# A change to a kernel

A Trainium2 kernel in raw Bass. Each change is traced through the code before it is run; then its result is given, and at the end why.

## The inputs

From the reference program:

~~~python
D_MODEL = 1024
BATCH = 1
SEQ = 1024
DEPTH = 2
GRID_W = 64
CTX_LEN = 256
N_MIXERS = 2
D_RNN = 1024
RG_HEADS = 8
RG_BLOCK = D_RNN // RG_HEADS
RG_CONV = 4
RG_C = 8.0
POOL_WINDOWS = (2, 4, 8, 16)
N_POOL_GROUPS = len(POOL_WINDOWS)
POOL_GROUP = D_MODEL // N_POOL_GROUPS
D_FF = 3 * D_MODEL
FFN_CONV = 3
N_MOD = 6
N_RG_LAYERS = (DEPTH + 1) // 2
N_POOL_LAYERS = DEPTH // 2
EPS = 1e-6
kernel_name = "hybrid_rglru_pool_dit_trunk"
_drawn_inputs = setup_inputs
def setup_inputs(seed: int = 0) -> dict:
    key = jax.random.key(seed)
    ks = iter(jax.random.split(key, 32))
    f32 = jnp.float32
    def nrm(shape, scale):
        return jax.random.normal(next(ks), shape, f32) * scale
    a0 = jax.random.uniform(next(ks), (N_RG_LAYERS, 2, D_RNN), f32, 0.9, 0.999)
    return {
        "x": nrm((BATCH, SEQ, D_MODEL), 1.0),
        "c": nrm((BATCH, D_MODEL), 1.0),
        "ctx": nrm((BATCH, CTX_LEN, D_MODEL), 1.0),
        "c_ctx": nrm((D_MODEL,), 1.0),
        "ada_w": nrm((DEPTH, D_MODEL, N_MOD * D_MODEL), 0.5 * D_MODEL ** -0.5),
        "ada_b": nrm((DEPTH, N_MOD * D_MODEL), 0.01),
        "norm_pre_mix": 1.0 + nrm((DEPTH, D_MODEL), 0.05),
        "norm_post_mix": 1.0 + nrm((DEPTH, D_MODEL), 0.05),
        "norm_pre_ffn": 1.0 + nrm((DEPTH, D_MODEL), 0.05),
        "norm_post_ffn": 1.0 + nrm((DEPTH, D_MODEL), 0.05),
        "rg_w_in": nrm((N_RG_LAYERS, D_MODEL, 2 * D_RNN), D_MODEL ** -0.5),
        "rg_conv_w": nrm((N_RG_LAYERS, RG_CONV, D_RNN), RG_CONV ** -0.5),
        "rg_conv_b": nrm((N_RG_LAYERS, D_RNN), 0.01),
        "rg_gate_a_w": nrm((N_RG_LAYERS, 2, RG_HEADS, RG_BLOCK, RG_BLOCK), RG_BLOCK ** -0.5),
        "rg_gate_a_b": nrm((N_RG_LAYERS, 2, D_RNN), 0.01),
        "rg_gate_x_w": nrm((N_RG_LAYERS, 2, RG_HEADS, RG_BLOCK, RG_BLOCK), RG_BLOCK ** -0.5),
        "rg_gate_x_b": nrm((N_RG_LAYERS, 2, D_RNN), 0.01),
        "rg_lambda": jnp.log(a0) - jnp.log1p(-a0),
        "rg_w_out": nrm((N_RG_LAYERS, D_RNN, D_MODEL), D_RNN ** -0.5),
        "pool_w": nrm((N_POOL_LAYERS, N_POOL_GROUPS, POOL_GROUP, POOL_GROUP), POOL_GROUP ** -0.5),
        "pool_b": nrm((N_POOL_LAYERS, D_MODEL), 0.01),
        "pool_scale": 1.0 + nrm((N_POOL_LAYERS, D_MODEL), 0.1),
        "ffn_w_up": nrm((DEPTH, D_MODEL, 2 * D_FF), D_MODEL ** -0.5),
        "ffn_conv_w": nrm((DEPTH, FFN_CONV, D_FF), FFN_CONV ** -0.5),
        "ffn_conv_b": nrm((DEPTH, D_FF), 0.01),
        "ffn_w_down": nrm((DEPTH, D_FF, D_MODEL), D_FF ** -0.5),
    }
def setup_inputs(seed=0):
    import zlib
    import numpy as np
    out = dict(_drawn_inputs(seed))
    spreads = {}
    factors = {'ctx': 4.244,
     'norm_post_mix': 2.679,
     'norm_post_ffn': 2.917,
     'rg_conv_b': 6.093,
     'rg_gate_a_b': 39.289,
     'rg_gate_x_b': 23.543,
     'pool_b': 8.0,
     'ffn_conv_b': 8.0}
    for name, (base, spread) in spreads.items():
        noise = np.random.default_rng([zlib.crc32(name.encode()), seed]).standard_normal(out[name].shape)
        drawn = base * np.exp(spread * noise) if base else spread * noise
        out[name] = __import__('jax').numpy.asarray(drawn.astype(out[name].dtype))
    for name, factor in factors.items():
        out[name] = (out[name] * factor).astype(out[name].dtype)
    return out
~~~

## The kernel

This version passes the check below. Parts that the changes do not touch are left out, as marked.

~~~python
from contextlib import ExitStack
import concourse.bass as bass
from concourse import mybir
P = 128
D = 1024
T = 1024
NC_ = 256
KT = D // P
HF = 512
NH = 8
FJ = 3 * D // P
GW = 64
# ... lines 13 to 38 left out
def build_trunk(nc, xT, ctxT, params, ada, wA, wB, wC, gatew, poolw, poolcnt, ident_in, outT):
    with ExitStack() as top:
# ... lines 41 to 55 left out
        rawC, S1, rawA = sb("rawC", [P, D]), sb("S1", [P, T]), sb("rawA", [P, D])
        Y = sb("Y", [P, KT, T])
# ... lines 58 to 60 left out
        S = [sb("S0", [P, T]), S1]
# ... lines 62 to 96 left out
        Ub, V, F_hi, t1, U2, So_hi, So_lo, E = overlay(
            112, ("Ub", [P, T + 2]), ("V", [P, T]), ("F_hi", [P, T], F32R), ("t1", [P, HF]), ("U2", [P, HF]),
            ("So_hi", [P, 3 * HF], F32R), ("So_lo", [P, 3 * HF], F32R), ("E", [P, KT, P]))
        So_raw, = overlay(134 + 1 / 128, ("So_raw", [P, 3 * HF]))
        acc1, = overlay(124 + 1 / 128, ("acc1", [P, T]))
        E_first, = overlay(128 + 1 / 128, ("E_first", [P, KT, P]))
# ... lines 103 to 110 left out
                 [T3_raw[:, k] for k in range(4)], [V[:, 0:HF], V[:, HF:T], acc1[:, 0:HF], acc1[:, HF:T]])
        OPS = {"11": (W_hi["A"], W_lo["A"], 0), "12": (W_hi["A"], W_lo["A"], HF),
               "S3": (W_hi["B"], W_lo["B"], 0), "22": (W_hi["B"], W_lo["B"], HF),
               "S1": (So_hi, So_lo, 0), "S2": (So_hi, So_lo, HF), "S4": (So_hi, So_lo, 2 * HF)}
        AGAINST = {"11": (H_hi[:, 0:4, 0:HF], H_lo[:, 0:4, 0:HF]), "12": (H_hi[:, 4:8, 0:HF], H_lo[:, 4:8, 0:HF]),
                   "S4": (H_hi[:, 4:8, HF:T], H_lo[:, 4:8, HF:T]), "22": (T_hi[3], T_lo[3]),
                   "S1": (T_hi[0], T_lo[0]), "S2": (T_hi[1], T_lo[1]), "S3": (T_hi[2], T_lo[2])}
        PE_ORDER = ("11", "12", "S4", "S1", "S2", "S3", "22")
        READY_ORDER = ("11", "12", "S1", "S2", "S4", "S3", "22")
        READY_FIRST = ("S4", "S1", "11", "12", "S2", "S3", "22")
        MADE_ORDER = ("S1", "S2", "S3", "S4")
        ADDED = ("u0", "u2", "u1_part", "u1", "u3", "v1", "v0")
        def step_at(L, j):
            return UP * L + (j - 1)
        def nth(order, name, t):
            return len(order) * t + (order.index(name) + 1 - len(order))
        def done_at(name, t):
            return nth(PE_ORDER, name, t)
        def ready_at(name, t, first=False):
            return nth(READY_FIRST if first else READY_ORDER, name, t)
        def unit_at(s, L, j=0):
            return N_STD + (2 * L + j if s == "A" else L)
        def raw_at(s, L, j=0):
            if isinstance(j, int) and j < 2:
# ... lines 135 to 141 stand in the diff
            return nth(ADDED, name, t)
        OUT = {"11": 2, "12": 3, "S4": 6, "S1": 7, "S2": 2, "S3": 3, "22": 2}
        ZT_hi, ZT_lo = overlay(("ZT_hi", [P, KT, T], F32R), ("ZT_lo", [P, KT, T], F32R))
        band, cnt1, edge = overlay(96, ("band", [P, BAND_AT[-1]], F32R), ("cnt1", [P, T]),
                                   ("edge", [P, len(WINDOWS), 2, GW]))
        pool_w, spare = overlay(128 + 1 / 128, ("pool_w", [P, 2, D]), ("spare", [P, 2 * D], F32R))
        cc, cnt_row = overlay(145 + 1 / 128, ("cc", [P, 3, len(WINDOWS) * KT]), ("cnt_row", [P, P]))
        cnt3, = overlay(120 + 1 / 128, ("cnt3", [P, T]))
        cnt = (raw["C"][:], cnt1[:], Ub[:, 0:T], cnt3[:])
        ps = top.enter_context(nc.psum_tensor("ps", [P, 8, 512], F32))
        AB01, AB23, AB45, AB67 = (ps[:, b:b + 2, :] for b in (0, 2, 4, 6))
        par_full, ctx_full, const_full = sem("par_full"), sem("ctx_full"), sem("const_full")
        x_full = [sem(f"x_full{q}") for q in range(4)]
        res_full = [sem(f"res_full{q}") for q in range(4)]
        ada_first_full = [sem(f"ada_first_full{q}") for q in range(4)]
        e_full, e1_full = sem("ada_full"), sem("ada_unit1_full")
        raw_full = {s: sem(f"raw_full_{s}") for s in "ABC"}
        w_hi = {s: sem(f"w_hi_{s}") for s in "ABC"}
        w_ready = {s: sem(f"w_ready_{s}") for s in "ABC"}
        made, op_hi, op_ready, op_done = sem("combined"), sem("op_hi"), sem("op_ready"), sem("op_done")
        t_raw, t_hi, t_lo, t4_lo = sem("t_raw"), sem("t_hi"), sem("t_lo"), sem("t4_lo")
        t1_made, up_added = sem("t1_made"), sem("up_added")
        x_saved = [sem(f"x_saved{q}") for q in range(2)]
        last_full, lastw_hi, lastw_ready = sem("last_w_full"), sem("last_w_hi"), sem("last_w_ready")
# ... lines 166 to 173 left out
        ada_out, ada_added, coef_ready = sem("ada_out"), sem("ada_added"), sem("coef_ready")
# ... lines 175 to 192 left out
        u_evac, tap_done, conv_a, conv_done = sem("u_evac"), sem("tap_done"), sem("conv_a"), sem("conv_done")
        gelu_done, f_mul, f_hi, f_ready = sem("gelu_done"), sem("f_mul"), sem("f_hi"), sem("f_ready")
        d_done, d_added, d_copied = sem("d_done"), sem("d_added"), sem("d_copied")
# ... lines 196 to 207 left out
        def flat(banks):
            return banks.rearrange("p a b -> p (a b)")
# ... lines 210 to 258 left out
        def _(sp_):
# ... lines 260 to 270 left out
            def load_unit(e):
                if isinstance(e, int) and e < 4:
                    sp_.wait_ge(red_made, 4 * NH + (0, 0, 2, 1)[e])
                else:
                    sp_.wait_ge(red_made, 4 * NH + e - 2)
                    if isinstance(e, int) and e == 4:
                        sp_.wait_ge(ada_out, NH + 3)
                dst, full = (E_first, e1_full) if isinstance(e, int) and e in (1, 3) else (E, e_full)
                sp_.dma_start(dst[:], ada[48 + e].rearrange("p (k m) -> p k m", k=KT)).then_inc(full, 16)
# ... lines 280 to 289 left out
            for q in range(4):
                load_x(q, Y, x_full)
# ... lines 292 to 300 left out
            sp_.wait_ge(ada_out, 1)
# ... lines 302 to 311 left out
            with sp_.Fori(1, NH - 1) as hd:
# ... lines 313 to 323 left out
            for n in range(NH + 2, N_STD + 1):
                load_raw("A", n)
                load_raw("B", n)
                if n == NH + 4:
# ... lines 328 to 330 left out
                    load_unit(1)
                    load_unit(0)
# ... lines 333 to 350 left out
            def load_up(L, j):
                n = N_STD - REPEATED + FJ * L + j
                first = isinstance(j, int) and j == 2
                if first:
                    sp_.wait_ge(w_ready["A"], unit_at("A", L, 1) + 1)
                else:
                    sp_.wait_ge(made, made_at("S4", step_at(L, j - 1)))
                    if isinstance(j, int) and j == 3:
                        sp_.wait_ge(op_ready, ready_at("12", step_at(L, 2), True))
                sp_.dma_start(raw["A"][:], wA[n]).then_inc(raw_full["A"], 16)
                if first:
                    sp_.wait_ge(w_ready["B"], unit_at("B", L) + 1)
                else:
                    sp_.wait_ge(op_ready, ready_at("22", step_at(L, j - 1)))
                sp_.dma_start(raw["B"][:], wB[n]).then_inc(raw_full["B"], 16)
            def load_down(L, j):
                sp_.wait_ge(d_done, 8 * (FJ * L + j))
                sp_.dma_start(raw["C"][:], wC[FJ * L + j]).then_inc(raw_full["C"], 16)
            def ffn_loads(L, j):
                load_down(L, j - 1)
                if L == 0:
                    load_unit(2 * j)
                    load_unit(2 * j + 1)
                if not (isinstance(j, int) and j > FJ - 3):
                    load_up(L, j + 2)
            def ffn(L):
                save_x(2 * L, 0)
                if L == 0:
                    load_unit(3)
                    load_unit(2)
                save_x(2 * L, 1)
# ... lines 382 to 389 stand in the diff
                sp_.dma_start(raw["B"][:], wC[FJ * L + FJ - 1]).then_inc(last_full, 16)
                ffn_loads(L, FJ - 1)
                reload_x(L)
            ffn(0)
            sp_.wait_ge(ada_out, NH + 1 + FJ)
            sp_.dma_start(pool_w[:], poolw.rearrange("u p c -> p u c")).then_inc(poolw_full, 16)
            sp_.wait_ge(conv_done, FJ)
            sp_.wait_ge(lastw_ready, 1)
            sp_.dma_start(raw["B"][:], wB[N_STD - REPEATED + FJ]).then_inc(raw_full["B"], 16)
            for g in (1, 2, 3, 0):
                if g == 3:
                    sp_.wait_ge(d_done, 8 * FJ)
                sp_.dma_start(cnt[g], poolcnt[g:g + 1, :].to_broadcast([P, T])).then_inc(cnt_full[g], 16)
            sp_.dma_start(raw["A"][:], wA[N_STD - REPEATED + FJ]).then_inc(raw_full["A"], 16)
            load_second(1)
            load_extra(1)
            ffn(1)
            for h in range(2):
                for m in range(KT):
                    wait_new(sp_, 3, h, m)
                    sp_.dma_start(outT[:, m, hs(h)], X[:, m, hs(h)]).then_inc(out_done, 16)
            sp_.wait_ge(out_done, 16 * 2 * KT)
        @block.tensor
        def _(pe):
# ... lines 414 to 422 left out
            def ada_direct(out):
                pe.wait_ge(e_full, 32)
                pe.wait_ge(e1_full, 32)
                for i, tile in enumerate((E, E_first)):
                    for k in range(KT):
                        mm = pe.matmul(out[:, i:i + 1], tile[:, k], silu_c[:, k, 0:1], start=k == 0, stop=k == KT - 1)
                mm.then_inc(ada_out, 1)
# ... lines 430 to 446 left out
            def ada_columns(n_red, n, out):
# ... lines 448 to 450 left out
                mm.then_inc(ada_out, 1)
# ... lines 452 to 508 left out
            mm.then_inc(ada_out, 1)
            norm(0, 0)
            norm(0, 1)
            def head(hd, last=False):
# ... lines 513 to 519 left out
                for gi in range(4):
                    if gi == 0:
                        pe.wait_ge(rec_evac, hd + 1)
                    elif gi == 1:
                        pe.wait_ge(ada_added, hd + 1)
# ... lines 525 to 540 left out
            pe.wait_ge(ada_added, 1)
# ... lines 542 to 544 left out
            with pe.Fori(1, NH - 1) as hd:
# ... lines 546 to 574 left out
                pe.wait_ge(y_evac, m + 1 if m < 4 else m + 5)
                for k in range(KT):
                    if m == 0:
                        wait_gated(1, k)
                    if (m, k) == (1, 1):
                        pe.wait_ge(y_evac, KT)
                        ada_columns(4 * NH, 4, ps[:, 7, 0:4])
                    if (m, k) == (1, 3):
                        square_sums(1, 0)
                    if (m, k) == (1, 7):
                        spread(1, 0)
                    if (m, k) == (5, 5):
                        square_sums(2, 0)
                    if (m, k) == (6, 1):
                        spread(2, 0)
                    mm = product(s, k * P, [(ps[:, m % 4], H_hi[:, k, hs(1)], H_lo[:, k, hs(1)])],
                                 k == 0, k == KT - 1)
                mm.then_inc(unit_done[s], 1)
            def down(L, j):
                c = FJ * L + j
                first = isinstance(j, int) and j == 0
                pe.wait_ge(w_ready["C"], DN * L + j + 1)
                pe.wait_ge(f_ready, DN * L + j + 1)
                for m in range(KT):
# ... lines 599 to 608 stand in the diff
                            pe.wait_ge(ada_added, NH + 2 + j)
                    elif m == 2:
                        pe.wait_ge(up_added, added_at("v1", step_at(L, j + 1)))
                    else:
                        pe.wait_ge(d_added, d_count(L, 8 * c + m - 2))
                    b = (0, 4, 2)[m % 3] if first else (4, 0, 6)[m % 3]
                    product("C", m * P, [(ps[:, b + h], F_hi[:, hs(h)], F_lo[:, hs(h)]) for h in range(2)])\
                        .then_inc(d_done, 1)
            def down_last(L):
                c = FJ * (L + 1) - 1
                q = 3 + 4 * L
                bank = (6, 7, 0, 1, 4, 5)
                def half_tile(n, last):
                    h, m = divmod(n, KT)
                    s, hi, lo = ("A", W_hi["B"], W_lo["B"]) if last else ("C", F_hi, F_lo_last)
                    return product(s, m * P, [(ps[:, bank[n % 6]], hi[:, hs(h)], lo[:, hs(h)])], not last, last)
                pe.wait_ge(w_ready["C"], DN * (L + 1))
                pe.wait_ge(f_ready, DN * (L + 1))
                pe.wait_ge(d_added, d_count(L, 8 * (c - 1)))
                pe.wait_ge(up_added, added_at("v1", UP * (L + 1)))
                for n in range(6):
                    if n == 2 and L == 0:
                        pe.wait_ge(ada_added, NH + FJ)
                    half_tile(n, False)
                pe.wait_ge(lastw_ready, L + 1)
                pe.wait_ge(last_ready, 2 * L + 1)
                for n in range(6):
                    half_tile(n, True).then_inc(d_done, 1)
                for n in range(6, 2 * KT):
                    if n == KT:
                        pe.wait_ge(last_ready, 2 * L + 2)
                    pe.wait_ge(d_added, d_count(L, 8 * (c - 1) + n - 5))
                    half_tile(n, False)
                    half_tile(n, True).then_inc(d_done, 1)
# ... lines 643 to 645 left out
                        square_sums(q, 0)
                    if n == 11:
                        spread(q, 0)
                square_sums(q, 1)
                spread(q, 1)
            def quarter(name, t, first=False):
                hi, lo, at = OPS[name]
                right = AGAINST[name]
                pe.wait_ge(op_ready, ready_at(name, t, first))
                for k in range(KT // 2):
                    if first and name == "22":
                        pe.wait_ge(t4_lo, 4 * (t // UP) + k + 1)
                    elif first and name in MADE_ORDER[:3]:
                        pe.wait_ge(t_lo, 12 * (t // UP) + 4 * MADE_ORDER.index(name) + k + 1)
                    for w, part in ((hi, 0), (hi, 1), (lo, 0)):
                        mm = pe.matmul(ps[:, OUT[name]], w[:, at + k * P:at + k * P + P], right[part][:, k],
                                       start=k == 0 and w is hi and part == 0,
                                       stop=k == KT // 2 - 1 and w is lo)
                mm.then_inc(op_done, 1)
            def ffn_step(L, j):
                t, c = step_at(L, j), FJ * L + j
                static = isinstance(j, int)
                first, last = static and j == 2, static and j == FJ - 1
# ... lines 669 to 682 stand in the diff
                quarter("S1", t, first)
                pe.wait_ge(t1_made, t)
                quarter("S2", t, first)
                pe.wait_ge(up_added, added_at("u0", t))
                quarter("S3", t, first)
                pe.wait_ge(up_added, added_at("u2", t))
                quarter("22", t, first)
                if not last:
                    down(L, j - 1)
            def first_pair(L, h):
                a, b, c = ("A", AB01), ("B", AB45), ("C", AB23)
                joint = 6 if h else 0 if L == 0 else KT
                order = [(u, k) for k in range(joint) for u in (a, b)]
                order += [(u, k) for u in (a, b) for k in range(joint, KT)]
                order += [(c, k) for k in range(KT)]
                for (s, banks), k in order:
                    if k == 0 and s == "C":
                        pe.wait_ge(extra_ready, L + 2)
                        if L == 0:
                            pe.wait_ge(y_evac, 2 * KT)
                    elif k == 0:
                        pe.wait_ge(w_ready[s], unit_at(s, L) + 1)
                    wait_h(pe, 2 + 2 * L, h, k)
                    if (L, h, s) == (0, 0, "A"):
                        if k == 0:
                            pe.wait_ge(y_evac, KT + 5)
                        if k == 3:
                            square_sums(1, 1)
                        if k == 7:
                            spread(1, 1)
                    mm = product(s, k * P, [piece(banks, H_hi, H_lo, k, h)], k == 0, k == KT - 1)
                    if h == 1 and k == KT - 1:
                        mm.then_inc(extra_done if s == "C" else unit_done[s], 1)
            def ffn(L):
                first_pair(L, 0)
                if L == 0:
                    pe.wait_ge(cols_full, 16)
# ... lines 720 to 734 stand in the diff
                    ffn_step(L, j)
                ffn_step(L, FJ - 1)
                down_last(L)
            ffn(0)
            norm(4, 0)
            def z_tile(i):
                b = 2 * (i % 3)
                if i == 0:
                    pe.wait_ge(poolw_full, 16)
                if i >= 3:
                    pe.wait_ge(zt_lo, i - 2)
                for g in range(4):
                    if i % 4 == 0:
                        pe.wait_ge(tile_affine, 2 * i + 2 * g + 2)
                    for k in range(2):
                        c = (g % 2) * 512 + k * 256
                        mm = pe.matmul(ps[:, b + g // 2, (g % 2) * 256:(g % 2) * 256 + 256],
                                       Y[:, 2 * g + k, i * P:i * P + P], pool_w[:, g // 2, c:c + 256],
                                       start=k == 0, stop=k == 1)
                mm.then_inc(z_done, 1)
            def window_sums(n):
                h, mt = n // KT, BOX_TILES[n]
                g, out = mt // 2, ps[:, n % 4]
# ... lines 758 to 801 left out
        def _(act):
# ... lines 803 to 808 left out
            def round_down(L, j):
                n = DN * L + j
                act.wait_ge(raw_full["C"], 16 * n + 16)
                if not (isinstance(n, int) and n == 0):
                    act.wait_ge(d_done, 8 * (FJ * L + j))
                A(W_hi["C"][:], raw["C"][:], ACT.Copy).then_inc(w_hi["C"], 1)
            def round_op(name, L, j):
                t = step_at(L, j)
                dst, _, at = OPS[name]
                if name in ("S1", "S2", "S4"):
                    act.wait_ge(made, made_at(name, t))
                    src, src_at = So_raw, at
                else:
                    s = "A" if name[0] == "1" else "B"
                    src, src_at = raw[s], at
                    act.wait_ge(raw_full[s], 16 * raw_at(s, L, j) + 16)
                    if name == "S3":
                        act.wait_ge(made, made_at("S3", t))
                    if isinstance(j, int) and j == 2:
                        act.wait_ge(unit_done[s], unit_at(s, L, 1) + 1)
                    else:
                        act.wait_ge(op_done, done_at(name, t - 1))
                A(dst[:, at:at + HF], src[:, src_at:src_at + HF], ACT.Copy).then_inc(op_hi, 1)
            def square(q, h, p, src, scale=1.0, bias=0.0):
# ... lines 833 to 835 left out
                elif q in (4, 6):
# ... lines 837 to 840 left out
                elif p < 2:
                    if q:
                        act.wait_ge(ssq_done[1], q)
                elif p >= 4:
# ... lines 845 to 850 left out
            def fill_h(i, L, ffn_part, h, ks=range(KT)):
                for k in ks:
                    act.wait_ge(x_scaled, 16 * i + 8 * h + k + 1)
                    c = 48 * L + 24 * ffn_part + k
                    if k % 2 == 0:
                        A(H_hi[:, k, hs(h)], Y[:, k, hs(h)], ACT.Identity, bias=M[:, c:c + 1]).then_inc(h_hi, 1)
                    else:
                        A(Y[:, k, hs(h)], Y[:, k, hs(h)], ACT.Identity, bias=M[:, c:c + 1]).then_inc(affine_made, 1)
                        act.wait_ge(affine_made, AFFINE_BASE[i] + 4 * h + k // 2 + 1)
                        A(H_hi[:, k, hs(h)], Y[:, k, hs(h)], ACT.Copy).then_inc(h_hi, 1)
# ... lines 861 to 872 left out
            for h in range(2):
                for m in range(KT):
                    act.wait_ge(x_full[m // 2], 16)
                    square(0, h, m, Y[:, m, hs(h)])
# ... lines 877 to 885 left out
            def gated_hi(h, k):
                act.wait_ge(gy_made, k + 1)
                A(H_hi[:, k, hs(h)], Y[:, k, hs(h)], ACT.Copy).then_inc(h_hi, 1)
            def head(hd, last=False):
# ... lines 890 to 894 left out
                A(rec[:, 2 + LAT:2 + TA], flat(ps[:, 1:3, :]), ACT.Copy).then_inc(rec_evac, 1)
# ... lines 896 to 901 left out
                for gi in range(4):
# ... lines 903 to 908 left out
                    A(dst[:, LAT:TA], flat(ps[:, b + 1:b + 3, :]), ACT.Sigmoid, bias=col(name, d * NH + hd))\
# ... lines 910 to 933 left out
                A(Y[:, hd], flat(AB67), ACT.Gelu_apprx_tanh).then_inc(g_made, 1)
# ... lines 935 to 942 left out
            with act.Fori(1, NH - 1) as hd:
# ... lines 944 to 965 left out
            for m in range(KT):
                act.wait_ge(out0_done, m + 1)
                square(1, 0, m, ps[:, m])
                A(Y[:, m, hs(0)], ps[:, m], ACT.Copy).then_inc(y_evac, 1)
# ... lines 970 to 975 left out
            def fill_ffn(L, h, ks=range(KT)):
                act.wait_ge(coef_ready, 2 + 2 * L)
                fill_h(1 + 2 * L, L, 1, h, ks)
            for m in range(KT):
# ... lines 980 to 988 left out
                if m < 5:
                    A(Y[:, m, hs(1)], ps[:, m % 4], ACT.Copy).then_inc(y_evac, 1)
                if m == KT - 1:
                    fill_ffn(0, 0, (6, 7))
                    round_hi(s, n + 1)
                    for e in (5, 6):
                        A(Y[:, e, hs(1)], ps[:, e % 4], ACT.Copy).then_inc(y_evac, 1)
# ... lines 996 to 1008 left out
            def round_t(L, n):
                for k in range(KT // 2):
                    act.wait_ge(t_raw, 16 * L + (0, 8, 4, 12)[n] + k + 1)
# ... lines 1012 to 1023 left out
                    act.wait_ge(up_added, added_at("u2", t - 1))
                A(t1[:], ps[:, OUT["11"]], ACT.Copy).then_inc(t1_made, 1)
            def copy_u(L, j, banks):
                if j:
                    act.wait_ge(extra_done, L + 1)
                else:
                    act.wait_ge(unit_done["A"], unit_at("A", L) + 1)
                if FJ * L + j:
                    act.wait_ge(conv_done, FJ * L + j)
                A(Ub[:, 1:T + 1], flat(banks), ACT.Copy).then_inc(u_evac, 1)
                act.wait_ge(u_evac, 2 * L + j + 1)
                if j:
                    act.wait_ge(f_mul, DN * L + j)
                tap(L, j)
            def round_f(L, j):
                act.wait_ge(f_mul, DN * L + j + 1)
                A(F_hi[:], S[1][:], ACT.Copy).then_inc(f_hi, 1)
            def ffn_first(L):
                round_second(L)
                copy_u(L, 0, AB01)
                round_t(L, 0)
                gelu(L, 0)
                round_t(L, 2)
                round_f(L, 0)
# ... lines 1048 to 1061 stand in the diff
                    round_op(name, L, 2)
            def copy_down(L, m):
                act.wait_ge(d_done, 8 * FJ * L + m + 1)
                A(Y[:, m], flat((AB01, AB45, AB23)[m % 3]), ACT.Copy).then_inc(d_copied, 1)
            def ffn_step(L, j):
                t = step_at(L, j)
                static = isinstance(j, int)
                last = static and j == FJ - 1
                round_f(L, j - 1)
                copy_p1(t)
                round_down(L, j - 1)
                if not last:
                    round_op("11", L, j + 1)
                    round_op("12", L, j + 1)
                    round_op("S1", L, j + 1)
                else:
                    act.wait_ge(last_full, 16 * L + 16)
                    act.wait_ge(op_done, done_at("12", t))
                    A(W_hi["A"][:], raw["B"][:], ACT.Copy).then_inc(lastw_hi, 1)
                act.wait_ge(up_added, added_at("u1", t))
                act.wait_ge(f_mul, DN * L + j)
                tap(L, j)
                if not last:
                    round_op("S2", L, j + 1)
                    round_op("S4", L, j + 1)
                    round_op("S3", L, j + 1)
                    round_op("22", L, j + 1)
# ... lines 1089 to 1096 left out
            def ffn(L):
# ... lines 1098 to 1100 left out
                with act.Fori(3, FJ - 1) as j:
                    ffn_step(L, j)
                ffn_step(L, FJ - 1)
                for n in range(2 * KT):
                    act.wait_ge(d_added, d_count(L, 8 * (FJ * (L + 1) - 2) + n + 1))
                    square(q, n // KT, n % KT, Y[:, n % KT, hs(n // KT)])
# ... lines 1107 to 1113 left out
            def affine(h):
                for k in range(KT):
                    act.wait_ge(x_scaled, 32 + 8 * h + k + 1)
                    A(Y[:, k, hs(h)], Y[:, k, hs(h)], ACT.Identity, bias=M[:, 48 + k:49 + k])\
                        .then_inc(tile_affine, 1)
            def z_hi(i):
                act.wait_ge(z_done, i + 1)
                A(ZT_hi[:, i], flat((AB01, AB23, AB45)[i % 3]), ACT.Copy).then_inc(zt_hi, 1)
# ... lines 1122 to 1137 left out
            act.wait_ge(d_done, 8 * FJ)
# ... lines 1139 to 1141 left out
            for n in range(2 * KT):
                h, mt = n // KT, BOX_TILES[n]
                act.wait_ge(pool_evac, n + 1)
                square(5, h, n % KT, Y[:, mt, hs(h)], col("pool_scale", mt), pbs[:, mt:mt + 1])
                A(Y[:, mt, hs(h)], Y[:, mt, hs(h)], ACT.Identity, scale=col("pool_scale", mt),
# ... lines 1147 to 1162 left out
        def _(pool):
# ... lines 1164 to 1170 left out
            def lo_of_odd(i, h, ks=range(1, KT, 2)):
                for k in ks:
                    pool.wait_ge(h_hi, H_BASE[FILL[i]] + 8 * h + k + 1)
                    TT(H_lo[:, k, hs(h)], Y[:, k, hs(h)], H_hi[:, k, hs(h)].bitcast(F32), ALU.subtract)\
# ... lines 1175 to 1192 left out
            def add_odd(i, h, ms):
                for m in ms:
# ... lines 1195 to 1199 left out
                    TT(X[:, m, hs(h)], X[:, m, hs(h)], Y[:, m, hs(h)], ALU.add).then_inc(x_new[1], 1)
            def combine(name, L, j):
# ... lines 1202 to 1204 left out
                dst, a, b, op, before = {
                    "S1": (S1_, B1, B2, ALU.add, None), "S2": (S2_, S1_, A1, ALU.subtract, "S1"),
                    "S3": (B1, A1, B1, ALU.subtract, "S1"), "S4": (S4_, A2, S2_, ALU.subtract, "S2")}[name]
# ... lines 1208 to 1238 left out
            def gated_lo(h, k):
                pool.wait_ge(h_hi, gated_at(h, k))
                TT(H_lo[:, k, hs(h)], Y[:, k, hs(h)], H_hi[:, k, hs(h)].bitcast(F32), ALU.subtract)\
# ... lines 1242 to 1258 left out
            with pool.Fori(1, NH - 1) as hd:
# ... lines 1260 to 1285 left out
            def lo_of_op(name, L, j):
                t = step_at(L, j)
                hi, lo, at = OPS[name]
                if name in ("S1", "S2", "S4"):
                    src = So_raw[:, at:at + HF]
                    if name != "S4":
                        pool.wait_ge(made, made_at("S2" if name == "S1" else "S4", t))
# ... lines 1293 to 1296 left out
            def ffn_first(L):
                lo_of_unit("A", unit_at("A", L, 1))
                combine("S1", L, 2)
# ... lines 1300 to 1303 left out
                combine("S4", L, 2)
# ... lines 1305 to 1337 left out
            def ffn(L):
                ffn_first(L)
                ffn_step(L, 2)
                with pool.Fori(3, FJ - 1) as j:
# ... lines 1342 to 1351 left out
            pool.wait_ge(ada_out, NH + 1 + FJ)
# ... lines 1353 to 1397 left out
        def _(dve):
# ... lines 1399 to 1433 left out
            def ada_sum(p, i):
                dve.wait_ge(ada_out, NH + 1 + p)
# ... lines 1436 to 1440 left out
            def ada_quad(hd):
# ... lines 1442 to 1444 left out
                for k in range(KT):
# ... lines 1446 to 1452 left out
                    else:
                        dve.wait_ge(ada_out, hd + 1)
                        STT(red[:], rows, s_k, total, ALU.mult, ALU.add).then_inc(red_made, 4)
            def add_ada_bias(out, first, n, count):
                dve.wait_ge(ada_out, count)
                TT(M[:, bass.ds(first, n)], out, col("ada_b", first, n), ALU.add).then_inc(ada_added, 1)
# ... lines 1459 to 1468 left out
            def scale_tiles(i, q, h, src, fill=True, ks=range(KT)):
                dve.wait_ge(rb_done[h], q + 1)
                for k in ks:
                    STT(Y[:, k, hs(h)], src[:, k, hs(h)], cA[:, i, k:k + 1], ps[:, rb_bank(q, h)],
                        ALU.mult, ALU.mult).then_inc(x_scaled, 1)
                    if fill and k % 2:
# ... lines 1475 to 1477 left out
                        STT(H_lo[:, e, hs(h)], Y[:, e, hs(h)], M[:, c:c + 1], H_hi[:, e, hs(h)].bitcast(F32),
                            ALU.add, ALU.subtract).then_inc(h_ready[0], 1)
            def gate_tiles(i, q, h, ms):
                dve.wait_ge(rb_done[h], q + 1)
                for m in ms:
                    STT(Y[:, m, hs(h)], Y[:, m, hs(h)], cG[:, i, m:m + 1], ps[:, rb_bank(q, h)],
                        ALU.mult, ALU.mult).then_inc(y_scaled, 1)
                    if m % 2:
# ... lines 1486 to 1490 left out
                        TT(X[:, m - 1, hs(h)], X[:, m - 1, hs(h)], Y[:, m - 1, hs(h)], ALU.add)\
# ... lines 1492 to 1550 left out
            dve.wait_ge(ada_out, 1)
            first = ps[:, 2, 0:2 * ADA0].rearrange("p (m v) -> p m v", v=2)
            TT(M[:, 0:ADA0], first[:, :, 0], col("ada_b", 0, ADA0), ALU.add)
            TT(Mc[:], first[:, :, 1], col("ada_b", 0, ADA0), ALU.add).then_inc(ada_added, 1)
            dve.wait_ge(ada_added, 1)
# ... lines 1556 to 1564 left out
            scale_tiles(0, 0, 0, Y)
            scale_tiles(0, 0, 1, Y)
# ... lines 1567 to 1591 left out
            def combine(hd):
# ... lines 1593 to 1596 left out
                TT(Y[:, hd], Y[:, hd], TH[0][:, LAT:TA], ALU.mult).then_inc(gy_made, 1)
            def gated_lo(h, k):
                dve.wait_ge(h_hi, gated_at(h, k))
                TT(H_lo[:, k, hs(h)], Y[:, k, hs(h)], H_hi[:, k, hs(h)].bitcast(F32), ALU.subtract)\
                    .then_inc(gated_dve, 1)
            def head(hd, last=False):
# ... lines 1603 to 1608 left out
                if last:
                    dve.wait_ge(ada_added, NH)
# ... lines 1611 to 1614 left out
                if not last:
                    convolve(hd + 1)
                    add_ada_bias(ps[:, 3, 0:4], ADA0 + 4 * hd, 4, hd + 2)
# ... lines 1618 to 1626 left out
            with dve.Fori(1, NH - 1) as hd:
# ... lines 1628 to 1630 left out
            add_ada_bias(ps[:, 7, 0:4], ADA0 + 4 * (NH - 1), 4, NH + 1)
            dve.wait_ge(ada_added, NH + 1)
            gates(1, 0, 1).then_inc(coef_ready, 1)
            norm_scale(1, 0)
            ada_sum(0, 1)
            dve.wait_ge(coef_ready, 2)
            gate_tiles(0, 1, 0, range(KT))
            chain_sums(2, 0, range(1, KT))
            chain_sums(1, 1, range(1, 4))
            norm_scale(2, 0)
            chain_sums(1, 1, (4,))
            scale_tiles(1, 2, 0, X, ks=range(6))
            chain_sums(1, 1, (5, 6))
            scale_tiles(1, 2, 0, X, ks=(6, 7))
            dve.wait_ge(sq_made[1], 16)
            dve.tensor_copy(Y[:, KT - 1, hs(1)], ps[:, 3]).then_inc(y_evac, 1)
            norm_scale(1, 1)
            ada_sum(0, 0)
            dve.wait_ge(y_evac, 2 * KT)
            gate_tiles(0, 1, 1, range(KT))
            chain_sums(2, 1, range(1, chain_end(2, 1)))
            norm_scale(2, 1)
            scale_tiles(1, 2, 1, X)
            def add_down(L, j):
                for m in range(KT):
# ... lines 1656 to 1664 stand in the diff
                coefs(2, 1, 0)
                coefs(3, 1, 1)
                shift_steps(1)
                gates(2, 1, 0)
                gates(3, 1, 1).then_inc(coef_ready, 1)
                dve.wait_ge(coef_ready, 4)
                dve.wait_ge(cols_step, 1)
                TS(cc[:, 2], cc[:, 1], ROUNDER, None, ALU.add).then_inc(cols_step, 1)
                dve.wait_ge(cols_step, 2)
                TS(cc[:, 0], cc[:, 2], -ROUNDER, -1.0, ALU.add, ALU.mult).then_inc(cols_ready, 1)
            def add_down_last(L):
                i, q = 1 + 2 * L, 3 + 4 * L
                for n in range(2 * KT):
                    h, m = divmod(n, KT)
                    dve.wait_ge(d_done, 8 * (FJ * (L + 1) - 2) + n + 1)
                    TT(Y[:, m, hs(h)], Y[:, m, hs(h)], ps[:, (6, 7, 0, 1, 4, 5)[n % 6]], ALU.add)\
                        .then_inc(d_added, 1)
                    if n == 3 and L == 0:
                        ada_sum(FJ - 1, 1)
                    if n == 9 and L == 0:
                        later_coefs()
                    if n in (3, 5, 7):
                        even_sum(q, 0, n - 1)
# ... lines 1688 to 1710 left out
            def right_raws(L):
# ... lines 1712 to 1716 left out
                for k in range(half):
                    minus(T_raw[0][k], Y[:, k, hs(1)], Y[:, k, hs(0)]).then_inc(t_raw, 1)
                dve.wait_ge(x_saved[1], 64 * (L + 1))
                for k in range(half):
                    if k == 2:
                        taps(L, 0)
                    if k % 2:
                        minus(T_raw[2][k], Y[:, k + half, hs(1)], Y[:, k, hs(1)]).then_inc(t_raw, 1)
                    else:
                        STT(T_raw[2][k], Y[:, k + half, hs(1)], dM[:, k:k + 1], Y[:, k, hs(1)],
                            ALU.add, ALU.subtract).then_inc(t_raw, 1)
                gated(L, 0)
                dve.wait_ge(x_saved[0], 64 * (L + 1))
                for k in range(half):
                    dve.wait_ge(t_raw, 16 * L + half + k + 1)
                    if k % 2:
                        TT(T_raw[1][k], T_raw[2][k], Y[:, k, hs(0)], ALU.add).then_inc(t_raw, 1)
                    else:
                        STT(T_raw[1][k], Y[:, k, hs(0)], M[:, a + k:a + k + 1], T_raw[2][k],
                            ALU.add, ALU.add).then_inc(t_raw, 1)
                for k in range(half):
                    dve.wait_ge(t_raw, 16 * L + 2 * half + k + 1)
                    if k % 2:
                        minus(T_raw[3][k], T_raw[1][k], Y[:, k + half, hs(0)]).then_inc(t_raw, 1)
                    else:
                        c = a + k + half
# ... lines 1743 to 1750 stand in the diff
            def conv_left(L, j):
                c = FJ * L + j
                dve.wait_ge(tap_done, c + 1)
                STT(S[0][:], Ub[:, 0:T], col("ffn_conv_w", 72 * L + j), S[0][:], ALU.mult, ALU.add)\
                    .then_inc(conv_a, 1)
            def conv_right(L, j):
                c = FJ * L + j
                dve.wait_ge(conv_a, c + 1)
                STT(S[0][:], Ub[:, 2:T + 2], col("ffn_conv_w", 72 * L + 48 + j), S[0][:], ALU.mult, ALU.add)\
                    .then_inc(conv_done, 1)
            def taps(L, j):
                conv_left(L, j)
                conv_right(L, j)
            def gated(L, j):
                dve.wait_ge(gelu_done, FJ * L + j + 1)
                if isinstance(j, int) and j < 2:
                    if j:
                        dve.wait_ge(unit_done["A"], unit_at("A", L, 1) + 1)
                        dve.wait_ge(d_done, 8 * (FJ * L + j))
                    else:
                        dve.wait_ge(unit_done["B"], unit_at("B", L) + 1)
                    TT(S[1][:], S[0][:], flat(AB67 if j else AB45), ALU.mult).then_inc(f_mul, 1)
                else:
                    dve.wait_ge(d_done, 8 * (FJ * L + j))
                    dve.wait_ge(up_added, added_at("v0", step_at(L, j)))
                    TT(S[1][:], S[0][:], V[:], ALU.mult).then_inc(f_mul, 1)
            def ffn_first(L):
                if L == 0:
                    dve.wait_ge(cols_made, 1)
# ... lines 1780 to 1796 stand in the diff
                first, last = static and j == 2, static and j == FJ - 1
                p = {name: ps[:, OUT[name]] for name in OPS}
                u_0, u_1 = Ub[:, 1:HF + 1], Ub[:, HF + 1:T + 1]
                if not first:
                    conv_right(L, j - 1)
                if L == 0 and not first:
                    ada_sum(j - 1, 1)
                gated(L, j - 1)
                dve.wait_ge(op_done, done_at("12", t))
                dve.wait_ge(t1_made, t)
                TT(u_0, t1[:], p["12"], ALU.add).then_inc(up_added, 1)
                if L == 0:
                    if not first:
                        add_ada_bias(ps[:, 0, 0:2], 46 + 2 * j, 2, NH + 1 + j)
                    ada_sum(j, 0)
                dve.wait_ge(op_done, done_at("S2", t))
                TT(U2[:], t1[:], p["S2"], ALU.add).then_inc(up_added, 1)
                dve.wait_ge(up_added, added_at("u2", t))
                dve.wait_ge(op_done, done_at("S1", t))
                TT(u_1, U2[:], p["S1"], ALU.add).then_inc(up_added, 1)
                dve.wait_ge(up_added, added_at("u1_part", t))
                dve.wait_ge(op_done, done_at("S4", t))
                TT(u_1, u_1, p["S4"], ALU.add).then_inc(up_added, 1)
                dve.wait_ge(op_done, done_at("S3", t))
                TT(U2[:], U2[:], p["S3"], ALU.add).then_inc(up_added, 1)
                dve.wait_ge(up_added, added_at("u3", t))
                TT(V[:, hs(1)], U2[:], p["S1"], ALU.add).then_inc(up_added, 1)
# ... lines 1824 to 1839 left out
            def ffn(L):
                ffn_first(L)
                ffn_step(L, 2)
                with dve.Fori(3, FJ - 1) as j:
# ... lines 1844 to 1847 left out
            def z_lo(i):
                dve.wait_ge(zt_hi, i + 1)
                TT(ZT_lo[:, i], flat((AB01, AB23, AB45)[i % 3]), ZT_hi[:, i].bitcast(F32), ALU.subtract)\
# ... lines 1851 to 1854 left out
            for n in range(2 * KT):
# ... lines 1856 to 1859 left out
                TT(Y[:, mt, hs(h)], ps[:, n % 4], cnt[mt // 2][:, hs(h)], ALU.mult).then_inc(pool_evac, 1)
# ... lines 1861 to 1929 left out
~~~

## The check

Each version is built for the chip and then run in the instruction-level simulator with its race detector on. The run must end, and the outputs must be finite and agree with the reference within bounds. A version can fail by a data race, a semaphore race, a deadlock, NaN or inf, wrong values, a read of memory that it has not written, or a refusal by the build. The simulator fills memory that was never written with NaN and refuses most reads of bytes that still belong to an earlier tile.

## Change 1, to the kernel above

~~~diff
--- before.py
+++ after.py
@@ -135,7 +135,7 @@
                 return N_STD + (FJ * L + j if s == "A" else (FJ - 1) * L)
             return N_STD + (FJ * L + j if s == "A" else (FJ - 1) * L + j - 1)
         def d_count(L, n):
-            return n - 4 * (L + 1)
+            return n - 8 * (L + 1)
         def made_at(name, t):
             return nth(MADE_ORDER, name, t)
         def added_at(name, t):
@@ -382,8 +382,14 @@
                 load_up(L, 2)
                 sp_.wait_ge(extra_done, L + 1)
                 sp_.dma_start(raw["C"][:], wC[FJ * L]).then_inc(raw_full["C"], 16)
+                load_down(L, 1)
+                if L == 0:
+                    load_unit(4)
                 load_up(L, 3)
-                with sp_.Fori(2, FJ - 2) as j:
+                if L == 0:
+                    load_unit(5)
+                load_up(L, 4)
+                with sp_.Fori(3, FJ - 2) as j:
                     ffn_loads(L, j)
                 ffn_loads(L, FJ - 2)
                 sp_.wait_ge(op_ready, ready_at("22", UP * (L + 1)))
@@ -599,10 +605,10 @@
                     if first:
                         if m == 2:
                             pe.wait_ge(u_evac, 2 * L + 2)
-                        if m > 2 and m % 2:
-                            pe.wait_ge(d_copied, 4 * L + m // 2)
-                        elif m > 2:
-                            pe.wait_ge(d_added, d_count(L - 1, 8 * c) + m // 2 - 1)
+                            if L == 0:
+                                pe.wait_ge(ada_added, NH + 3)
+                        if m > 2:
+                            pe.wait_ge(d_copied, 8 * L + m - 2)
                     elif m < 2:
                         pe.wait_ge(d_added, d_count(L, 8 * c))
                         if m == (not (isinstance(j, int) and j == 1)) and L == 0:
@@ -669,14 +675,15 @@
                 if not (first and L == 0):
                     pe.wait_ge(up_added, added_at("v0", t - 1))
                 if first:
-                    pe.wait_ge(d_copied, 4 * (L + 1))
-                    pe.wait_ge(d_added, d_count(L, 8 * (c - 1)) - 1)
+                    pe.wait_ge(d_copied, 8 * L + 6)
                 quarter("11", t, first)
                 quarter("12", t, first)
-                pe.wait_ge(d_added, d_count(L, 8 * (c - 1)))
                 if first:
+                    pe.wait_ge(d_copied, 8 * (L + 1))
                     pe.wait_ge(f_mul, DN * L + 2)
-                elif L == 0:
+                else:
+                    pe.wait_ge(d_added, d_count(L, 8 * (c - 1)))
+                if L == 0 and not first:
                     pe.wait_ge(ada_added, NH + j)
                     ada_columns(4 * NH + 2 * j - 2, 2, ps[:, 0, 0:2])
                 quarter("S4", t, first)
@@ -720,15 +727,17 @@
                     pe.matmul(ps[:, 6, 8:8 + 4 * KT], cnt_row[0:4 * KT], ident[0:4 * KT, 0:4 * KT],
                               start=True, stop=True).then_inc(cols_made, 1)
                     ada_columns(4 * NH + 2, 2, ps[:, 6, 0:2])
-                    ada_direct(ps[:, 6, 2:4])
                 norm(2 + 4 * L, 1)
                 first_pair(L, 1)
                 pe.wait_ge(w_ready["A"], unit_at("A", L, 1) + 1)
                 if L == 0:
-                    pe.wait_ge(ada_added, NH + 3)
+                    pe.wait_ge(ada_added, NH + 2)
                 for k in range(KT):
                     mm = product("A", k * P, [piece(AB67, H_hi, H_lo, k, h) for h in range(2)], k == 0, k == KT - 1)
                 mm.then_inc(unit_done["A"], 1)
+                if L == 0:
+                    pe.wait_ge(u_evac, 2)
+                    ada_direct(ps[:, 3, 0:2])
                 down(L, 0)
                 ffn_step(L, 2)
                 with pe.Fori(3, FJ - 1) as j:
@@ -1048,14 +1057,18 @@
                 round_down(L, 0)
                 copy_u(L, 1, AB23)
                 round_t(L, 1)
+                for name in ("S4", "S1"):
+                    round_op(name, L, 2)
                 copy_down(L, 0)
-                for name in ("S4", "S1", "11", "12"):
+                copy_down(L, 1)
+                for name in ("11", "12"):
                     round_op(name, L, 2)
-                copy_down(L, 2)
+                for m in range(2, 6):
+                    copy_down(L, m)
                 round_op("S2", L, 2)
-                copy_down(L, 4)
+                copy_down(L, 6)
                 gelu(L, 1)
-                copy_down(L, 6)
+                copy_down(L, 7)
                 act.wait_ge(unit_done["A"], unit_at("A", L, 1) + 1)
                 round_t(L, 3)
                 for name in ("S3", "22"):
@@ -1656,9 +1669,6 @@
                     dve.wait_ge(d_done, 8 * (FJ * L + j) + m + 1)
                     b = (4, 0, 6)[m % 3]
                     TT(Y[:, m], Y[:, m], flat(ps[:, b:b + 2, :]), ALU.add).then_inc(d_added, 1)
-            def copy_down(L, m):
-                dve.wait_ge(d_done, 8 * FJ * L + m + 1)
-                dve.tensor_copy(Y[:, m], flat((AB01, AB45, AB23)[m % 3])).then_inc(d_added, 1)
             def later_coefs():
                 add_ada_bias(ps[:, 3, 0:2], 46 + 2 * FJ, 2, NH + 1 + FJ)
                 dve.wait_ge(ada_added, NH + 1 + FJ)
@@ -1743,8 +1753,8 @@
                         STT(T_raw[3][k], T_raw[1][k], M[:, c:c + 1], Y[:, k + half, hs(0)],
                             ALU.subtract, ALU.subtract).then_inc(t_raw, 1)
                 dve.wait_ge(t_raw, 16 * L + 4 * half)
-            def right_lo(L, n, ks=range(KT // 2)):
-                for k in ks:
+            def right_lo(L, n):
+                for k in range(KT // 2):
                     dve.wait_ge(t_hi, 16 * L + (0, 8, 4, 12)[n] + k + 1)
                     TT(T_lo[n][:, k], T_raw[n][k], T_hi[n][:, k].bitcast(F32), ALU.subtract)\
                         .then_inc(t_lo, 1)
@@ -1780,17 +1790,13 @@
                     dve.wait_ge(ada_out, NH + 2)
                     dve.reciprocal(cc[:, 1], ps[:, 6, 8:8 + 4 * KT]).then_inc(cols_step, 1)
                     add_ada_bias(ps[:, 6, 0:2], 48, 2, NH + 2)
-                    add_ada_bias(ps[:, 6, 2:4], 50, 2, NH + 3)
                 right_raws(L)
+                if L == 0:
+                    add_ada_bias(ps[:, 3, 0:2], 50, 2, NH + 3)
                 right_lo(L, 0)
-                copy_down(L, 1)
                 taps(L, 1)
-                copy_down(L, 3)
-                right_lo(L, 1, (0, 1))
-                copy_down(L, 5)
-                right_lo(L, 1, (2, 3))
+                right_lo(L, 1)
                 right_lo(L, 2)
-                copy_down(L, 7)
             def ffn_step(L, j):
                 t = step_at(L, j)
                 static = isinstance(j, int)
~~~

### Trace

1. The diff, in order.
   - `d_count` subtracts 8 per layer instead of 4.
   - SP: the trip j = 2 of `ffn_loads` is peeled and interleaved (raw C, E, raw A/B), and the loop starts at 3.
   - PE `down` with `first`: `d_copied` replaces the mixed waits, and `ada_added` NH+3 is waited at m = 2.
   - PE `ffn_step`: the first-step waits go to `d_copied` 8L+6 and 8(L+1).
   - PE `ffn`: `ada_direct` moves from `ps[:, 6, 2:4]`, before `norm`, to `ps[:, 3, 0:2]`, after the second A unit. The wait before that unit drops to NH+2.
   - ACT: `round_op` of S4 and S1 moves before `copy_down(L, 0)`, and ACT makes all eight copies into Y.
   - DVE: `copy_down` is removed, `right_lo` loses `ks`, and the bias add of 50 moves after `right_raws`.

2. `d_count`. With FJ = 24, `add_down` covers 21 chunks (168 adds) and `add_down_last` adds 16, so 184 per layer. At L = 0, c = 1, the old count 8-4 held DVE's four copies; the new one is 0. At L = 1, c = 25, it is 200-16 = 184, which is correct. The last stage starts at 8·22-8 = 168, which also matches. The count closes.

3. SP. The old trip j = 2 did `load_down(1)`, units 4 and 5, `load_up(4)`; the new lines do the same around `load_up(3)`. Could `load_down(L, 1)` now block what it waits for? It needs `d_done` 8, so all of `down(0, 0)`. That needs raw C (issued just before), `f_ready`, and `d_copied` up to 5. ACT reaches copy 4 after rounding S4, S1, 11 and 12, whose raw A and B come from `load_up(L, 2)`, issued earlier. No cycle appears. `load_unit(4)` waits for `ada_out` NH+3, issued on PE ahead of `down(0, 0)`.

4. PSUM in `down(L, 0)`. Tiles rotate over banks 0-1, 4-5, 2-3. m = 3 reuses 0-1 and waits `8 * L + m - 2` = 1, copy 0; m = 7 reuses 4-5 and waits 5, copy 4. In step 2, "11" and "12" write banks 2 and 3, last used by m = 5; `d_copied` 8L+6 is copy 5. S4 and S1 use banks 6 and 7, guarded by `f_mul` DN·L+2. S2 follows `d_copied` 8(L+1). All closed.

5. `ada_direct` on bank 3. The old holder is AB23, drained by `copy_u(L, 1, AB23)`; `pe.wait_ge(u_evac, 2)` covers that. DVE reads the result before `ada_added` NH+3, which PE waits for at m = 2 before writing banks 2-3. The bank is safe. Bank 6 before the AB67 product needs only the add of 48, which is NH+2.

6. DVE blocking: the add of 50 waits `ada_out` NH+3, which needs `u_evac` 2, which needs `conv_done` 1. That comes from `taps(L, 0)` inside `right_raws`, ahead of the add. No deadlock.

7. SBUF operands of the moved `ada_direct`. It reads E and E_first. The overlay at 112 KiB adds up so: Ub takes 4104 bytes, to 116+1/128; V to 120+, F_hi to 124+, t1 to 126+, U2 to 128+. `So_hi` therefore occupies 128+ to 134+. `E_first` starts behind a gap of `128 + 1 / 128` and takes 4 KiB, to 132+. It is the same memory as So_hi columns 0 to 1023, the S1 and S2 parts. E is at 140+ and clear of these operands.

8. Is the ACT write of S1 ordered after that read? `round_op("S1", 0, 2)` writes `dst[:, at:at + HF]` = So_hi[:, 0:512], which is E_first k = 0 to 3. Its only wait is `act.wait_ge(made, made_at(name, t))`; the `unit_done`/`op_done` branch belongs to the raw operands. Before the change, `ada_direct` preceded `first_pair(L, 1)`, and `copy_u(L, 1)` waits `extra_done`, so the write came after it. Now `ada_direct` comes after that pair and after the whole A unit, and itself starts only when `u_evac` reaches 2.

9. Other chains that could order it. After `u_evac` 2, ACT waits `f_mul` 1 (`gated(0, 0)` in `right_raws`), then `t_raw` up to 12 for `round_t(L, 1)`, also in `right_raws`. DVE's wait on `ada_out` NH+3 comes after `right_raws`. `made` comes from Pool, whose raw A and B loads wait only `w_ready` of units already rounded. The first wait that implies `ada_direct` is `d_done` in `copy_down(L, 0)`, and the diff has moved S1 in front of it. Some Pool lines and part of `round_t` are left out, and a wait on `ada_out` there would close this; the diff adds none there, and the old order needed none. On the printed lines this is an unordered PE read against an ACT write.

10. Y under the new copies. DVE's T_raw[3] reads `Y[:, k + half, hs(0)]`, tiles 4 to 7, counted as `t_raw` 13 to 16. ACT overwrites Y[:, 4] in `copy_down(L, 4)`, having waited `t_raw` only to 16L+12 and then `d_done`. In the old code PE's m = 4 waited `d_added` for DVE's copy of tile 1, which came after `right_raws`. That link is removed.

11. Does anything replace it? At L = 0, m = 2 waits `ada_added` NH+3, and that add follows `right_raws`, so layer 0 is ordered. At L = 1 that wait is absent: `f_ready`, `u_evac` and `d_copied` all trace to `gated(L, 0)`, earlier DVE work, or ACT. `round_t(L, 3)`, which would wait for 16, comes after all the copies. Tile 4 is thus written with no order against the DVE read in layer 1. Tiles 0 to 3 close through T_raw[1]'s counts.

12. ACT copies against DVE `add_down(L, 1)`: its `d_done` 9 implies PE passed `d_copied` 8, so the additions see finished copies. This closes.

13. Ranking. Counts, banks and progress hold. Two unordered pairs remain, both on SBUF: E_first against So_hi's S1 in layer 0, met first, and Y tiles 4 to 7 between DVE and ACT in layer 1. The second rests on printed waits, though hidden Pool lines could close the first. The forecast is a data race report.

Verdict before the run: it fails with a data race (chance of passing: 12 in 100).

### Result

The version failed with a data race.

~~~text
RaceCondition: Single-core race (core 0)
WRITE(So_hi) without proper synchronization with prior op READ(E_first) which is PE instruction #1833, but this WRITE is only synchronized with PE instructions through #1776.
Prior Instruction I-1820 :  PE Matmult out=[dt.float32@ps_set+1537:[[4096, 128], [1, 1]]] in=[dt.float32@silu_c_set:[[16, 128], [1, 1]], dt.float32@E_first_set:[[1024, 128], [1, 128]]] start_tensor_calc=True stop_tensor_calc=False tile_size=(128, 128) tile_position=(0, 0) 
Current Instruction I-4458 : ACT Activation wait:S[combined]>=1 out=[dt.float32r@So_hi_set:[[1536, 128], [1, 512]]] in=[dt.float32@So_raw_set:[[1536, 128], [1, 512]], 0, 1, 0] func=ActivationFunctionType.Copy  update:S[op_hi]++1
~~~

## Trying a fix

Step 8 found it: I-4458, waiting `S[combined]>=1`, is `round_op("S1", 0, 2)`. It is synchronized with PE only through #1776, while the `ada_direct` read of `E_first` is #1833. ACT needs `ada_out` NH+3 first. Step 11's layer-1 Y overwrite needs `t_raw` 16L+16.

~~~diff
--- before.py
+++ after.py
@@ -1058,4 +1058,6 @@
                 copy_u(L, 1, AB23)
                 round_t(L, 1)
+                if L == 0:
+                    act.wait_ge(ada_out, NH + 3)
                 for name in ("S4", "S1"):
                     round_op(name, L, 2)
@@ -1064,4 +1066,5 @@
                 for name in ("11", "12"):
                     round_op(name, L, 2)
+                act.wait_ge(t_raw, 16 * L + 16)
                 for m in range(2, 6):
                     copy_down(L, m)
~~~

`ada_out` NH+3 is raised by the last `ada_direct` product, so S1 and S2 then write after every `E_first` read. PE reaches it on `u_evac` 2, which ACT gives earlier, so no cycle shows. `t_raw` 16L+16 comes from `right_raws`, which needs none of the copies. No count or space changes. The risk left is an overlap in unprinted T tiles, since DVE no longer waits `d_done` there in layer 1. Chance of passing: 80 in 100.

The patched version passed the check.

The run confirms that the patched version passes; it was not run on a chip. The `ada_out` wait cures the reported fault. The `t_raw` wait closes the layer-1 pair by the printed lines, but no run tested it alone. It stands before copies 2 and 3 too, though the printed lines ask for it only from copy 4. The forecast that `right_raws` "needs none of the copies" rests partly on left-out lines.

## Why change 1 failed

The deciding rule comes from the Trainium skill's architecture overview: engines run in parallel and synchronize only through semaphores. Before the change, `ada_direct` preceded `first_pair(L, 1)`, and `copy_u(L, 1, AB23)` waited for `extra_done`, so the write came later. After it, ACT writes the S1 part of `So_hi` on `made` alone, and nothing that ACT has waited for says that PE has finished reading `E_first` in the same bytes. The increment of `ada_out` sits on the last matmul of `ada_direct`, and the skill's TensorE page says matmuls complete in program order. On a chip the overwrite of ada weights is a real hazard, though timing may hide it; not run.

The trace in hindsight. The forecast was right. Step 8 decided it, with the layout of step 7 and the chains of step 9. One detail is too wide: step 13 counts Y tile 7 in the second race. `copy_down(L, 7)` stands after `gelu(L, 1)`, which consumes the result of `taps(L, 1)`, and DVE makes that after `right_raws`; the body of `gelu` is left out, but its wait for that result likely orders tile 7.

Step 9 rested partly on left-out Pool and `round_t` lines; the message settles that none of them orders the S1 write after the read. Steps 10 and 11 named a second race, ACT's copies into Y tiles from 4 on against DVE's T_raw[3] reads in layer 1. No run reported it. The patched version waits for all the `t_raw` counts of the layer before those copies, so the pass does not show whether the pair alone would have failed the check.

To carry over. When a read is moved later or an overwrite earlier, look up which buffers share the bytes in the overlay, and find the wait on the writer's engine that implies the reader has finished. When copies move to another engine, check each removed wait in every layer, since a wait under `L == 0` leaves layer 1 uncovered.
